# A change to a kernel

A Trainium2 kernel in raw Bass. Each change is traced through the code before it is run; then its result is given, and at the end why.

## The inputs

From the reference program:

~~~python
D_MODEL = 1024
BATCH = 1
SEQ = 1024
DEPTH = 1
CHUNK = 64
N_META = 16
BLOCK = 128
HEAD_DIM = 64
SWA_WINDOW = 128
SWA_WIN_CHUNKS = SWA_WINDOW // CHUNK
SWA_Q_HEADS = 8
SWA_KV_HEADS = 2
SWA_GROUP = SWA_Q_HEADS // SWA_KV_HEADS
SWA_WIDTH = SWA_Q_HEADS * HEAD_DIM
SWA_KV_WIDTH = SWA_KV_HEADS * HEAD_DIM
FOX_HEADS = 8
FOX_WIDTH = FOX_HEADS * HEAD_DIM
RMS_EPS = 1e-6
ATTN_SCALE = HEAD_DIM ** -0.5
NEG_INF = -1e30
IN_SPLITS = (SWA_WIDTH, SWA_KV_WIDTH, SWA_KV_WIDTH, SWA_WIDTH,
             FOX_WIDTH, FOX_WIDTH, FOX_WIDTH, FOX_WIDTH, FOX_HEADS,
             D_MODEL, D_MODEL)
D_IN = sum(IN_SPLITS)
kernel_name = "hybrid_swa_sink_fox_gated_block"
_drawn_inputs = setup_inputs
def setup_inputs(seed: int = 0) -> dict:
    key = jax.random.key(seed)
    ks = jax.random.split(key, 12)
    f32 = jnp.float32
    x = jax.random.normal(ks[0], (BATCH, SEQ, D_MODEL), f32)
    meta_tokens = jax.random.normal(ks[1], (N_META, D_MODEL), f32)
    g_pre = 1.0 + 0.1 * jax.random.normal(ks[2], (DEPTH, D_MODEL), f32)
    w_in = jax.random.normal(ks[3], (DEPTH, D_MODEL, D_IN), f32) * D_MODEL ** -0.5
    b_forget = 3.0 + 0.5 * jax.random.normal(ks[4], (DEPTH, FOX_HEADS), f32)
    b_gate = 0.1 * jax.random.normal(ks[5], (DEPTH, 2, D_MODEL), f32)
    sinks = 0.5 * jax.random.normal(ks[6], (DEPTH, SWA_KV_HEADS, SWA_GROUP), f32)
    w_up_swa = jax.random.normal(ks[7], (DEPTH, SWA_WIDTH, D_MODEL), f32) * SWA_WIDTH ** -0.5
    w_up_fox = jax.random.normal(ks[8], (DEPTH, FOX_WIDTH, D_MODEL), f32) * FOX_WIDTH ** -0.5
    w_out = jax.random.normal(ks[9], (DEPTH, D_MODEL, D_MODEL), f32) * D_MODEL ** -0.5
    g_post = 1.0 + 0.1 * jax.random.normal(ks[10], (DEPTH, D_MODEL), f32)
    return {"x": x, "meta_tokens": meta_tokens, "g_pre": g_pre, "w_in": w_in,
            "b_forget": b_forget, "b_gate": b_gate, "sinks": sinks,
            "w_up_swa": w_up_swa, "w_up_fox": w_up_fox, "w_out": w_out, "g_post": g_post}
def setup_inputs(seed=0):
    import zlib
    import numpy as np
    out = dict(_drawn_inputs(seed))
    spreads = {}
    factors = {}
    for name, (base, spread) in spreads.items():
        noise = np.random.default_rng([zlib.crc32(name.encode()), seed]).standard_normal(out[name].shape)
        drawn = base * np.exp(spread * noise) if base else spread * noise
        out[name] = __import__('jax').numpy.asarray(drawn.astype(out[name].dtype))
    for name, factor in factors.items():
        out[name] = (out[name] * factor).astype(out[name].dtype)
    return out
~~~

## The kernel

This version passes the check below. Parts that the changes do not touch are left out, as marked.

~~~python
from contextlib import ExitStack
import numpy as np
import concourse.bass as bass
from concourse import mybir
F32 = mybir.dt.float32
F32R = mybir.dt.float32r
BF16 = mybir.dt.bfloat16
ALU = mybir.AluOpType
ACT = mybir.ActivationFunctionType
P = 128
D_MODEL = 1024
SEQ = 1024
N_META = 16
LENGTH = SEQ + N_META
HEAD = 64
HEADS = 8
CHUNK = 64
KT = D_MODEL // P
HK = KT // 2
NQ = SEQ // P
NK = NQ + 1
BANK = 512
EPS = 1e-6
SCALE = HEAD ** -0.5
MASK = -1e30
BIG = 3e38
PAIRS = 4
# ... lines 28 to 47 left out
SLOTS_A = 4
FILL = 4
OPS = 7
PRODUCT_BANKS = 6
# ... lines 52 to 58 stand in the diff
PROB_RING = 3
FIRST_SLOT = 2
UNITS = (((0,), (1, 4), (2, 3)), ((0,), (1,), (2,), (3,), (4,), (5, 8), (6, 7)))
REC_UNITS = ((4, 5, 6, 7, 7), (2, 3, 3, 4, 4))
# ... lines 63 to 75 left out
def plain_steps():
# ... lines 77 to 79 left out
        kind, j = PLAIN[e]
        st = dict(kind="project", name=PLAIN[e], entry=e, c=c, t0=TOKENS[c][0], w=TOKENS[c][1], k=count["chunk"])
# ... lines 82 to 84 left out
        st = dict(kind="drain", ch=ch)
# ... lines 86 to 94 left out
    def values(e):
        groups = []
        for x, tiles in enumerate((range(0, 4), range(4, 8), range(8, 9))):
            who = ("act", "dve")[count["group"] % 2]
            count[who] += 1
            groups.append(dict(g=count["group"], who=who, n=count[who], tiles=list(tiles), use=count["stage"]))
            count["group"] += 1
            count["stage"] += 1
        return dict(kind="values", entry=e, name=PLAIN[e], groups=groups)
# ... lines 104 to 107 left out
    steps.append(dict(kind="u_square", n=0))
# ... lines 109 to 156 left out
    for n in range(NQ + 1):
        who = ("act", "dve")[count["group"] % 2] if n < NQ else "dve"
        count[who] += 1
        steps.append(dict(kind="tokens", n=n, g=count["group"], who=who, done=count[who], use=count["stage"]))
# ... lines 161 to 235 left out
def attention_steps():
# ... lines 237 to 239 left out
        return dict(kind=kind, j=j, q=q, i=tiles[0], u=u, tiles=unit_tiles(q, tiles), last=tiles == UNITS[q][-1])
    def score(i):
        return item("score", i)
    def trans(i):
        return item("trans", i)
    def item(kind, i):
        return dict(kind=kind, i=i, j=i % PAIRS, t=i // PAIRS)
# ... lines 247 to 253 left out
    for u, (j, q, tiles) in enumerate(units):
        last = tiles == UNITS[q][-1]
        x = u % per
        steps.append(dict(kind="tile", j=j, q=q, i=tiles[0], u=u, tiles=unit_tiles(q, tiles)))
# ... lines 258 to 268 left out
        if slot:
            steps.append(score(next_item))
        for kind, back in (("acc", 1), ("values", LAG)):
# ... lines 272 to 278 left out
        steps += [x for x in closes if x["kind"] == "den"]
        if unvalued is not None:
            steps.append(dict(kind="pv_swa", t=unvalued))
            unvalued = None
        if untransposed is not None:
            steps.append(trans(untransposed))
            if untransposed % PAIRS == PAIRS - 1:
                unvalued = untransposed // PAIRS
        steps += [x for x in closes if x["kind"] != "den"]
        if last:
            closing.append((u + 2, [dict(kind="den", j=j, q=q)]))
# ... lines 290 to 302 left out
        if j == PAIRS - 1:
            for at, part, c0, c1 in SPLIT_TURNS:
                if x == at:
                    steps.append(dict(kind="split_y", s=part, c0=c0, c1=c1))
            if x == per - 1:
                steps.append(dict(kind="split_y", s=2 * PAIRS - 1, c0=0, c1=1))
    for kind, back in (("values", 2), ("acc", 1), ("values", 1)):
        steps.append(of_unit(kind, len(units) - back))
    for _, extra in closing:
        steps += extra
    steps.append(dict(kind="split_y", s=2 * PAIRS - 1, c0=1, c1=2))
# ... lines 314 to 321 stand in the diff
        if st["kind"] == "split_y":
            st["n"] = splits
            splits += 1
    return steps, uses, units
def merge_steps():
# ... lines 327 to 330 left out
    for n, (d, b, c) in enumerate(order):
        steps.append(dict(kind="up", d=d, b=b, c=c, n=n))
# ... lines 333 to 339 left out
        if (b, c) == (1, 0) and 2 <= d < 2 + HK:
            steps.append(dict(kind="split_out", k=d - 2))
    steps += [dict(kind="split_out", k=k) for k in range(HK, KT)]
    for n in range(NQ):
        steps.append(dict(kind="out", n=n))
    return steps, {x: n for n, x in enumerate(order)}, pairs
def build(nc, x, meta_tokens, g_pre, w_in, b_forget, b_gate, sinks, w_up_swa, w_up_fox, w_out, g_post,
# ... lines 347 to 351 left out
    steps_c, ms_uses, units = attention_steps()
# ... lines 353 to 358 left out
    wus_v = w_up_swa.rearrange("o (g k p) c -> (o g) p k c", g=2, p=HEAD)
# ... lines 360 to 368 left out
    with ExitStack() as ctx:
        def sb(name, shape, dt=F32, on=ctx):
            return on.enter_context(nc.sbuf_tensor(name, shape, dt))
        def sem(name):
            return ctx.enter_context(nc.semaphore(name))
        PS = ctx.enter_context(nc.psum_tensor("PS", [P, 8, BANK], F32))
        ident = sb("ident", [P, P])
        ones = sb("ones", [P, HEAD])
# ... lines 377 to 386 left out
        den = sb("den", [P, PROB_RING, 2])
# ... lines 388 to 395 left out
        uB2_hi = sb("uB2_hi", [P, HK, BANK], F32R, on=ph1)
        uB2_lo = sb("uB2_lo", [P, HK, BANK], F32R, on=ph1)
        early = ExitStack()
        uB1_hi = sb("uB1_hi", [P, HK, BANK], F32R, on=early)
        uB1_lo = sb("uB1_lo", [P, HK, BANK], F32R, on=early)
# ... lines 401 to 512 left out
        wo_hi = sb("wo_hi", [P, HK, D_MODEL], F32R, on=ph3)
        early_raw = ExitStack()
        wo_raw = sb("wo_raw", [P, HK, D_MODEL], on=early_raw)
        early_raw.close()
        wo_lo = sb("wo_lo", [P, HK, D_MODEL], F32R, on=ph3)
# ... lines 518 to 575 left out
        folded = sem("folded")
# ... lines 577 to 586 left out
        ms_filled = sem("ms_filled")
        ms_freed = {"dve": sem("ms_freed_dve"), "act": sem("ms_freed_act")}
        far_ready = sem("far_ready")
        swa_max = sem("swa_max")
        swa_sink = sem("swa_sink")
# ... lines 592 to 599 stand in the diff
        acc_done = {"pool": sem("acc_done_pool"), "dve": sem("acc_done_dve")}
        rec_done = sem("rec_done")
        fox_y = sem("fox_y")
        y_hi_ready = sem("y_hi_ready")
# ... lines 604 to 630 left out
        def w_source(slot, kind, j):
            if kind in ("qs", "zs"):
                base = COL_QA if kind == "qs" else COL_ZA
                return [(slot[:, :, g * HEAD:(g + 1) * HEAD],
                         w_v[:, :, base + (j + PAIRS * g) * HEAD:base + (j + PAIRS * g + 1) * HEAD])
# ... lines 636 to 642 left out
        for e, (kind, j) in enumerate(PLAIN):
# ... lines 644 to 651 left out
        for st in steps_a:
# ... lines 653 to 659 left out
        for st in steps_a:
            if st["kind"] == "values":
                for g in st["groups"]:
                    group_owner[g["g"]] = (group_freed[g["who"]], g["n"])
            elif st["kind"] == "columns":
                group_owner[st["g"]] = (group_freed[st["who"]], st["n"])
            elif st["kind"] == "tokens":
                group_owner[st["g"]] = (group_freed[st["who"]], st["done"])
# ... lines 668 to 672 left out
        def u_part(low, k, t0, w):
            if t0 + w <= HALF:
                return (uA_lo if low else uA_hi)[:, k, t0:t0 + w]
            if k < HK:
                return (uB1_lo if low else uB1_hi)[:, k, t0 - HALF:t0 - HALF + w]
            return (uB2_lo if low else uB2_hi)[:, k - HK, t0 - HALF:t0 - HALF + w]
        def u_group(low, n, half):
            if n <= 4:
                c0, r = (0, N_META) if n == 0 else (N_META + (n - 1) * P, P)
                return (uA_lo if low else uA_hi)[:, HK * half:HK * half + HK, c0:c0 + r]
# ... lines 683 to 686 left out
        def bank4(bank, r):
            return PS[:, bank, :].rearrange("p (k t) -> p k t", k=4)[:, :, 0:r]
        def bank_of(k):
            return U_RING + k % 4
        B11 = [z[:, 0:HK, N_META:HALF] for z in (uA_hi, uA_lo)]
        B21 = [z[:, HK:KT, N_META:HALF] for z in (uA_hi, uA_lo)]
# ... lines 693 to 698 left out
        def product(p, name):
            return PS[:, at[p, name] % PRODUCT_BANKS, :]
        def op_source(p, name):
# ... lines 702 to 704 left out
            return slot[:, 0:HK, :] if name[2] == "1" else slot[:, HK:KT, :]
        RESULT = {"A12": (0, 0), "S3": (1, 1), "S4": (0, 1), "A22": (1, 0)}
        results, fold_n, n_fold, n_sum, n_use = {}, {}, 0, 0, 0
        consumed_n = finished_n = 0
        last_sums = []
        for i, (p, name) in enumerate(prods):
            if name == "S2":
                n_fold += 1
                fold_n[p, "U2"] = n_fold
            if name == "S3":
                n_fold += 1
                fold_n[p, "U3"] = n_fold
            if name in RESULT:
                who, half = RESULT[name]
                kind, j = COUPLES[p][who]
                r = dict(p=p, name=name, kind=kind, j=j, half=half, entry=who)
                n_fold += 1
                fold_n[p, name] = r["fold"] = n_fold
# ... lines 723 to 726 left out
                if name == "S3":
                    n_fold += 1
                    fold_n[p, "U4"] = n_fold
# ... lines 730 to 738 left out
        def product_freed(p, name):
            if name == "A11":
                return e1_ready, p + 1
            return folded, fold_n[p, {"S2": "U2", "S1": "U4", "S3": "U3"}.get(name, name)]
# ... lines 743 to 747 left out
            return (consumed, r["consumed"]) if r["kind"][0] == "g" else (finished, r["finished"])
        def q_column(kind, j):
            return q_scale[:, j:j + 1] if kind == "qs" else q_scale[:, PAIRS:PAIRS + 1]
# ... lines 751 to 756 stand in the diff
                engine.wait_ge(ms_freed[who], v)
        fin_n = {}
        for st in steps_c:
            if st["kind"] == "fin":
                fin_n[st["j"], st["q"]] = len(fin_n) + 1
        Y_SPLITS = sum(1 for st in steps_c if st["kind"] == "split_y")
        SWA_SPLITS = 1 + max(st["n"] for st in steps_c if st["kind"] == "split_y" and st["s"] < PAIRS)
        FOX_LOADS, FIRST_LOADS = 12, 11
        MAX_LOADS, MAX_ROWS = 3, HEAD + 2
        ITEMS = PAIRS * NQ
        CONST_LOADS = 4
        ALL_CLEARED = 17
        T_ORDER = (0, 2, 1, 3)
        first_preps = sum(1 for st in steps_a if st["kind"] == "prep")
        columns_freed = next(st["n"] for st in steps_a if st["kind"] == "columns")
# ... lines 772 to 777 stand in the diff
            if st["kind"] == "acc" and (st["q"], st["i"]) != (1, 0):
                for h in range(2):
                    n = 2 * st["u"] + h
                    acc_by[n] = "dve" if h and st["q"] and st["i"] <= 4 else "pool"
# ... lines 782 to 792 left out
        def stage_a_free(engine, n):
            if n >= SLOTS_A:
                engine.wait_ge(staged_a[n % SLOTS_A], 16 * (n // SLOTS_A))
        def stage_b_free(engine, n):
            if n >= SLOTS_B:
                engine.wait_ge(staged_b[n % SLOTS_B], 16 * (n // SLOTS_B))
        def stage_a_stored(engine, n):
            for s in range(SLOTS_A):
                engine.wait_ge(staged_a[s], 16 * sum(1 for x in range(n) if x % SLOTS_A == s))
        def stage_b_stored(engine, n):
            for s, v in enumerate(uses_b(n)):
                engine.wait_ge(staged_b[s], 16 * v)
        def prep_waits(engine, i):
            p, name = prods[i]
            if i < OPS - 1:
                engine.wait_ge(chunk_done, last_chunk[LATE_KF + i // 2] + 1)
            elif i < OPS:
                engine.wait_ge(transposed, tokens_done)
            elif i >= OPS:
                engine.wait_ge(product_done, i - OPS + 1)
            if name[0] == "S":
                engine.wait_ge(sums_ready, 4 * p + {"S1": 1, "S2": 2, "S3": 3, "S4": 4}[name])
            else:
                engine.wait_ge(*couple_target[p, 0 if name[1] == "1" else 1])
        def store_halves(queue, n, who, before):
            for x in range(2):
                cols = slice(x * BANK, (x + 1) * BANK)
                queue.wait_ge(result_ready[who], before + x + 1)
                queue.dma_start(out_v[n][:, cols], result[:, n % 2, cols]).then_inc(out_stored[n % 2], 16)
        def natural(n):
            return PS[:, 2 * (n % 4):2 * (n % 4) + 2, :].rearrange("p a b -> p (a b)")
        def load_queries_fox(queue, j, done, t0, t1, ready=None):
# ... lines 825 to 833 left out
            for h, row in enumerate((HEAD, 0)):
                queue.dma_start(QB[n][row:row + 1, h, cols].bitcast(F32),
                                max_dram[2 * j + h, t0:t1].rearrange("(o t) q -> o (t q)", o=1)).then_inc(done, 16)
        def load_keys_fox(queue, j, done, c0, c1):
            n, cols = j % 2, slice(c0, c1)
# ... lines 839 to 851 left out
        def _(sp):
# ... lines 853 to 879 left out
            def load_maxima(head):
# ... lines 881 to 891 left out
                sp.dma_start(max_k[HEAD:MAX_ROWS].bitcast(F32), neg_c_dram[:, head, :]).then_inc(max_loaded, 16)
# ... lines 893 to 907 left out
            with nc.allow_non_contiguous_dma(reason="small constants"):
# ... lines 909 to 924 left out
                for st in steps_a:
# ... lines 926 to 942 left out
                    elif st["kind"] == "tokens":
                        t0, r = token_rows(st["n"])
                        sp.wait_ge(group_freed[st["who"]], st["done"])
# ... lines 946 to 948 left out
                    elif st["kind"] == "values":
                        v = vd[0]
                        for g in st["groups"]:
                            n, tiles = g["use"], g["tiles"]
                            sp.wait_ge(group_freed[g["who"]], g["n"])
# ... lines 954 to 1055 left out
                sp.wait_ge(folded, n_fold)
                for st in steps_c:
# ... lines 1058 to 1071 left out
                    elif kind == "load_keys":
                        j, part = st["j"], st["part"]
                        sp.wait_ge(tile_done, 2 * st["u"])
                        c0, c1 = {None: (0, LENGTH), 0: (0, 5 * P), 1: (5 * P, LENGTH)}[part]
                        load_keys_fox(sp, j, fox_first[1] if part == 0 else fox_loaded[j], c0, c1)
# ... lines 1077 to 1083 left out
                        load_up(st["d"])
                    elif kind == "score" and st["j"] == PAIRS - 1 and st["t"] + 2 < NQ:
                        sp.wait_ge(ms_filled, st["ms"] + 1)
                        load_queries(st["t"] + 2)
# ... lines 1088 to 1094 stand in the diff
                for m in range(1, 4):
                    load_tanh(m)
                sp.wait_ge(fox_y, 2 * PAIRS)
                for k in range(HK):
# ... lines 1099 to 1105 left out
                for k in range(HK, KT):
                    sp.dma_start(wo_raw_late[:, k - HK, :], wo_v[:, k, :]).then_inc(wo_loaded[k], 16)
# ... lines 1108 to 1114 left out
        def _(pool):
# ... lines 1116 to 1125 left out
            for st in steps_a:
# ... lines 1127 to 1143 left out
                elif kind == "u_square" and st["n"] in POOL_GAINS:
# ... lines 1145 to 1148 left out
                    nc.gpsimd.tensor_tensor(x_all[:, n, :], x_all[:, n, :], g_pre_row[:, :],
                                            ALU.mult).then_inc(x_gained, 1)
# ... lines 1151 to 1157 left out
            for st in steps_c:
                kind = st["kind"]
                if kind == "norm":
# ... lines 1161 to 1163 left out
                    nc.gpsimd.tensor_tensor(probs[:, b, :, 0:W_SWA], probs[:, b, :, 0:W_SWA], scale,
                                            ALU.mult).then_inc(swa_normed, 1)
                elif kind == "acc":
                    j, q, i, u = st["j"], st["q"], st["i"], st["u"]
                    f = 2 * j + q
                    if i == 0 and f >= 2:
                        pool.wait_ge(ms_filled, den_ms[f - 2] + 1)
# ... lines 1171 to 1210 left out
        def _(act):
# ... lines 1212 to 1227 left out
            for st in steps_a:
# ... lines 1229 to 1285 left out
                elif kind == "drain" and "use" in st:
# ... lines 1287 to 1289 left out
                    nc.scalar.activation(stage_a[:, n % SLOTS_A, 0:ch["w"]], PS[:, bank_of(ch["k"]), 0:ch["w"]],
                                         ACT.Copy).then_inc(high_ready, 1)
                elif kind == "values":
                    for g in st["groups"]:
                        if g["who"] == "act":
                            n, w = g["use"], P * len(g["tiles"])
# ... lines 1296 to 1298 left out
                            nc.scalar.activation(stage_a[0:r, n % SLOTS_A, 0:w].bitcast(F32),
                                                 PS[0:r, g["g"] % V_RING, 0:w],
# ... lines 1301 to 1309 left out
            for i, (p, name) in enumerate(prods):
                if name == "A11":
# ... lines 1312 to 1314 left out
                    if p >= 2:
                        act.wait_ge(folded, fold_n[p - 2, "A12"])
                    act.wait_ge(product_done, i + 1)
                    nc.scalar.activation(e1[:, p % 2, :], product(p, name), ACT.Copy).then_inc(e1_ready, 1)
                if i in results:
# ... lines 1320 to 1322 left out
                    act.wait_ge(folded, r["fold"])
# ... lines 1324 to 1332 left out
                if i in turns:
# ... lines 1334 to 1337 left out
                    nc.scalar.activation(max_rows[:, j % 2, :], PS[0:2 * NQ, MAX_BANK, 0:P],
# ... lines 1339 to 1341 left out
            for st in steps_c:
                kind = st["kind"]
                if kind == "tile":
                    j, u = st["j"], st["u"]
                    for h in range(2):
# ... lines 1347 to 1351 left out
                        for i, at_, r0, w, keys, masked, shift in st["tiles"]:
                            ins = nc.scalar.activation(p_fox[0:keys, n % PT_RING, at_:at_ + w],
                                                       PS[0:keys, S_BANKS[n % S_RING], at_:at_ + w], ACT.Exp,
                                                       bias=neg_c_col[0:keys, i, 2 * j + h:2 * j + h + 1], scale=1.0)
                        ins.then_inc(fox_exp, 1)
                elif kind == "exp":
                    i, b = st["i"], st["i"] % PROB_RING
                    act.wait_ge(swa_max, i + 1)
                    act.wait_ge(ms_freed["dve"], ms_uses[score_ms[i]][1])
# ... lines 1361 to 1363 left out
                    for g in range(2):
                        nc.scalar.activation(probs[:, b, g, :], probs[:, b, g, :], ACT.Exp, bias=neg_max[:, b, g:g + 1],
                                             scale=-1.0, accum_out=den[:, b, g:g + 1]).then_inc(swa_exp, 1)
                elif kind == "trans" and st["who"] == "act":
# ... lines 1368 to 1374 stand in the diff
                    f = 2 * st["j"] + st["q"]
                    if f:
                        act.wait_ge(fox_y, f)
                    act.wait_ge(ms_filled, st["ms"] + 1)
                    nc.scalar.activation(den_row[:, :], PS[:, MS_BANKS[st["ms"] % 2], :],
                                         ACT.Copy).then_inc(ms_freed["act"], 1)
                elif kind == "split_y":
# ... lines 1382 to 1391 stand in the diff
                    split_up(st["d"], st["half"])
            for st in steps_d:
                kind = st["kind"]
                if kind == "split_up":
# ... lines 1396 to 1404 left out
                elif kind == "split_out":
                    k = st["k"]
                    act.wait_ge(wo_loaded[k], 16)
                    if k < HK:
                        nc.scalar.activation(wo_hi[:, k, :], wo_raw[:, k, :], ACT.Copy).then_inc(wo_hi_ready, 1)
                    else:
                        nc.scalar.activation(wo_hi_late[:, k - HK, :], wo_raw_late[:, k - HK, :],
# ... lines 1412 to 1430 left out
        def _(dve):
# ... lines 1432 to 1436 left out
            def root(base, n):
                b, h, t = (stat[:, base + x, n:n + 1] for x in (1, 2, 3))
                link(nc.vector.reciprocal(t, h))
                link(nc.vector.scalar_tensor_tensor(out=t, in0=t, scalar=b, in1=h, op0=ALU.mult, op1=ALU.add))
# ... lines 1441 to 1466 left out
            for st in steps_a:
                kind = st["kind"]
                if kind == "u_var":
                    n = st["n"]
                    dve.wait_ge(x_squared, n + 1)
                    nc.vector.tensor_scalar(stat[:, 1, n:n + 1], stat[:, 0, n:n + 1], 0.25 / D_MODEL, 0.25 * EPS,
                                            ALU.mult, ALU.add).then_inc(var_ready, 1)
# ... lines 1474 to 1476 left out
                elif kind == "u_norm":
# ... lines 1478 to 1482 left out
                    if n in POOL_GAINS:
                        dve.wait_ge(x_gained, POOL_GAINS.index(n) + 1)
                        nc.vector.tensor_scalar(x_all[:, n, :], x_all[:, n, :], stat[:, 3, n:n + 1], None,
                                                ALU.mult).then_inc(x_normed, 1)
                        continue
                    nc.vector.scalar_tensor_tensor(out=x_all[0:r, n, :], in0=x_all[0:r, n, :],
                                                   scalar=stat[0:r, 3, n:n + 1], in1=g_pre_row[0:r, :], op0=ALU.mult,
                                                   op1=ALU.mult).then_inc(x_normed, 1)
# ... lines 1491 to 1517 left out
                elif kind == "values":
                    for g in st["groups"]:
                        if g["who"] == "dve":
                            n, w = g["use"], P * len(g["tiles"])
# ... lines 1522 to 1524 left out
                            nc.vector.tensor_copy(stage_a[0:r, n % SLOTS_A, 0:w].bitcast(F32),
                                                  PS[0:r, g["g"] % V_RING, 0:w]).then_inc(group_freed["dve"], 1)
# ... lines 1527 to 1540 left out
                elif kind == "forget" and st["t"] == 0:
# ... lines 1542 to 1544 left out
                    nc.vector.tensor_scalar(neg_sink[:, :], sink[:, :], -1.0, None, ALU.mult).then_inc(cleared, 1)
# ... lines 1546 to 1550 left out
                    nc.vector.scalar_tensor_tensor(out=f_e[:, :], in0=f_x[:, :], scalar=-1.0, in1=f_x[:, :],
                                                   op0=ALU.mult, op1=ALU.max).then_inc(f_step, 1)
# ... lines 1553 to 1624 left out
            nc.vector.memset(max_q[HEAD:MAX_ROWS].bitcast(F32), 1.0).then_inc(max_table, 1)
# ... lines 1626 to 1628 left out
            for i, (p, name) in enumerate(prods):
# ... lines 1630 to 1643 left out
                if name == "S2":
                    if p == 0:
                        stage_a_stored(dve, count_a["stage"])
                    if p:
                        dve.wait_ge(folded, fold_n[p - 1, "S4"])
                    dve.wait_ge(e1_ready, p + 1)
                    dve.wait_ge(product_done, i + 1)
                    nc.vector.tensor_tensor(u2[:, :], e1[:, p % 2, :], product(p, name), ALU.add).then_inc(folded, 1)
                elif name == "S3":
                    dve.wait_ge(folded, fold_n[p, "U2"])
                    dve.wait_ge(product_done, i + 1)
                    nc.vector.tensor_tensor(u3[:, :], u2[:, :], product(p, name), ALU.add).then_inc(folded, 1)
                r = results.get(i)
                if r:
# ... lines 1658 to 1660 left out
                    if name != "A12":
                        dve.wait_ge(folded, fold_n[p, "U4" if name == "S4" else "U3"])
                    partial = {"A12": e1[:, p % 2, :], "S3": u3[:, :], "S4": u2[:, :], "A22": u3[:, :]}[name]
                    src = z_tmp[:, r["tmp"], :]
                    nc.vector.tensor_tensor(src, partial, product(p, "S1" if name == "S3" else name),
                                            ALU.add).then_inc(folded, 1)
# ... lines 1667 to 1677 left out
                if name == "S3":
                    nc.vector.tensor_tensor(u2[:, :], u2[:, :], product(p, "S1"), ALU.add).then_inc(folded, 1)
                n = r["use"]
                if kind[0] == "q":
# ... lines 1682 to 1684 left out
                    nc.vector.scalar_tensor_tensor(out=stage_b[:, (n + 1) % SLOTS_B, :], in0=src,
                                                   scalar=q_column(kind, r["j"]), in1=hi.bitcast(F32), op0=ALU.mult,
                                                   op1=ALU.subtract).then_inc(finished, 1)
                elif kind[0] == "z":
                    dst = stage_b[:, n % SLOTS_B, :].bitcast(F32)
                    dve.wait_ge(consumed, r["consumed"])
                    nc.vector.scalar_tensor_tensor(out=dst, in0=dst, scalar=1.0, in1=src, op0=ALU.add,
                                                   op1=ALU.mult).then_inc(finished, 1)
            dve.wait_ge(folded, n_fold)
# ... lines 1694 to 1701 left out
            for st in steps_c:
                kind = st["kind"]
                if kind == "score":
                    i, b, a = st["i"], st["i"] % PROB_RING, st["t"] % 2
                    dve.wait_ge(ms_filled, st["ms"] + 1)
                    if i == PAIRS:
                        dve.wait_ge(far_ready, NQ + 1)
                    if i >= 2:
                        dve.wait_ge(ms_freed["dve"], ms_uses[score_ms[i - 2]][1])
                    if i >= PROB_RING:
                        dve.wait_ge(ms_filled, trans_ms[i - PROB_RING] + 1)
# ... lines 1713 to 1720 left out
                    for g in range(2):
                        hh = st["j"] + PAIRS * g
                        nc.vector.tensor_tensor_reduce(probs[:, b, g, 0:W_SWA],
                                                       PS[:, MS_BANKS[st["ms"] % 2], g * W_SWA:(g + 1) * W_SWA],
                                                       bias, -steepness(hh), neg_sink[:, hh:hh + 1], ALU.add, ALU.min,
                                                       neg_max[:, b, g:g + 1]
                                                       ).then_inc(ms_freed["dve"] if g else swa_max, 1)
                elif kind == "norm":
                    i, b = st["i"], st["i"] % PROB_RING
                    dve.wait_ge(swa_exp, 2 * (i + 1))
                    if i >= PROB_RING:
                        dve.wait_ge(swa_normed, i - PROB_RING + 1)
                    nc.vector.reciprocal(rec[:, b, :], den[:, b, :]).then_inc(swa_rec, 1)
                elif kind == "trans" and st["who"] == "dve":
# ... lines 1735 to 1750 stand in the diff
                    (i, at_, r0, w, keys, masked, shift), = st["tiles"]
                    c0 = r0 - BANK * q
                    dst = acc[0:keys, f % 2, 1, c0:c0 + w]
                    other = p_fox[:, (n - 2) % PT_RING, :] if i == 1 else dst
                    if i == 1 and f >= 2:
                        dve.wait_ge(ms_filled, den_ms[f - 2] + 1)
# ... lines 1757 to 1761 left out
                elif kind == "rec":
                    f, c = 2 * st["j"] + st["q"], st["c"]
                    cols = slice(P * c, P * (c + 1))
                    dve.wait_ge(ms_freed["act"], ms_uses[den_ms[f]][1])
                    nc.vector.reciprocal(den_row[:, cols], den_row[:, cols]).then_inc(rec_done, 1)
                elif kind == "fin":
                    j, q = st["j"], st["q"]
                    f = 2 * j + q
                    yy = y[:, PAIRS + j, BANK * q:BANK * (q + 1)]
                    dve.wait_ge(rec_done, 4 * (f + 1))
                    dve.wait_ge(z_loaded[PAIRS + j], 16)
                    link(nc.vector.scalar_tensor_tensor(out=den_row[:, :], in0=den_row[:, :], scalar=0.5, in1=yy,
                                                        op0=ALU.mult, op1=ALU.mult))
                    dve.wait_ge(fox_valued, last_unit[j, q] + 1)
                    nc.vector.tensor_tensor(yy, PS[:, Y_BANKS[f % 2], :], den_row[:, :], ALU.mult).then_inc(fox_y, 1)
                elif kind == "split_y":
                    s, cols = st["s"], slice(BANK * st["c0"], BANK * st["c1"])
# ... lines 1779 to 1781 left out
            for st in steps_d:
                kind = st["kind"]
                if kind == "up":
# ... lines 1785 to 1788 left out
                    nc.vector.scalar_tensor_tensor(out=tanh_g[:, m % 4, b, :], in0=tanh_g[:, m % 4, b, :], scalar=1.0,
                                                   in1=PS[:, UP_BANK[d % 2, b, c], :], op0=ALU.add,
                                                   op1=ALU.mult).then_inc(gated, 1)
                elif kind == "merge":
# ... lines 1793 to 1795 left out
                    nc.vector.scalar_tensor_tensor(out=m_lo[:, d, tok], in0=tanh_g[:, (2 * d + c) % 4, 0, :],
                                                   scalar=0.5, in1=m_hi[:, d, tok].bitcast(F32), op0=ALU.mult,
                                                   op1=ALU.subtract).then_inc(m_ready, 1)
                elif kind == "split_out":
                    k = st["k"]
                    dve.wait_ge(wo_hi_ready, k + 1)
                    lo, rw, hi = ((wo_lo[:, k, :], wo_raw[:, k, :], wo_hi[:, k, :]) if k < HK else
                                  (wo_lo_late[:, k - HK, :], wo_raw_late[:, k - HK, :], wo_hi_late[:, k - HK, :]))
                    nc.vector.tensor_tensor(lo, rw, hi.bitcast(F32), ALU.subtract).then_inc(wo_ready, 1)
                elif kind == "out":
                    n = st["n"]
                    dve.wait_ge(out_squared, 2 * n + 1)
                    if n == NQ - 1:
                        dve.wait_ge(out_stored[n % 2], 16 * (n // 2))
                        nc.vector.tensor_tensor(result[:, n % 2, 0:BANK], natural(n)[:, 0:BANK], g_post_row[:, 0:BANK],
                                                ALU.mult).then_inc(result_scaled, 1)
                    link(nc.vector.tensor_scalar(stat[:, 9, n:n + 1], stat[:, 4, n:n + 1], 0.25 / D_MODEL,
                                                 0.25 * EPS, ALU.mult, ALU.add))
                    dve.wait_ge(out_squared, 2 * n + 2)
                    nc.vector.scalar_tensor_tensor(out=stat[:, 5, n:n + 1], in0=stat[:, 8, n:n + 1],
                                                   scalar=0.25 / D_MODEL, in1=stat[:, 9, n:n + 1], op0=ALU.mult,
                                                   op1=ALU.add).then_inc(out_var, 1)
                    if n == NQ - 1:
                        nc.vector.tensor_tensor(result[:, n % 2, BANK:], natural(n)[:, BANK:], g_post_row[:, BANK:],
                                                ALU.mult).then_inc(result_scaled, 1)
# ... lines 1821 to 1824 left out
                    if n == NQ - 1:
                        dve.wait_ge(again_loaded[n % AGAIN_RING], 16 * (n // AGAIN_RING + 1))
                        for x in range(2):
                            cols = slice(x * BANK, (x + 1) * BANK)
                            dve.wait_ge(result_scaled, n + 2 + x)
                            nc.vector.scalar_tensor_tensor(out=result[:, n % 2, cols], in0=result[:, n % 2, cols],
                                                           scalar=stat[:, 7, n:n + 1],
                                                           in1=x_again[:, n % AGAIN_RING, cols], op0=ALU.mult,
# ... lines 1833 to 1836 left out
                    for x in range(1 if n < NQ - 2 else 2):
                        cols = slice(0, D_MODEL) if n < NQ - 2 else slice(x * BANK, (x + 1) * BANK)
                        nc.vector.scalar_tensor_tensor(out=result[:, n % 2, cols], in0=natural(n)[:, cols],
                                                       scalar=stat[:, 7, n:n + 1], in1=g_post_row[:, cols],
                                                       op0=ALU.mult, op1=ALU.mult).then_inc(result_scaled, 1)
        @block.tensor
        def _(pe):
# ... lines 1844 to 1862 left out
            for st in steps_a:
# ... lines 1864 to 1925 left out
                elif kind == "values":
                    pe.wait_ge(*drained[last_chunk[st["entry"]]])
                    for g in st["groups"]:
                        free_bank_of(g["g"])
                        for x, i in enumerate(g["tiles"]):
                            r = min(P, LENGTH - P * i)
                            ins = pe.transpose(PS[0:r, g["g"] % V_RING, x * P:(x + 1) * P], v_t[:, P * i:P * i + r],
                                               ident[:, :])
                        ins.then_inc(transposed, 1)
                elif kind == "columns":
                    pe.wait_ge(neg_c_ready, 1)
                    free_bank_of(st["g"])
                    for i in range(NK):
                        r = min(P, LENGTH - P * i)
                        ins = pe.transpose(PS[0:r, st["g"] % V_RING, i * HEADS:(i + 1) * HEADS],
                                           neg_c_rows[:, P * i:P * i + r], ident[0:HEADS, 0:HEADS])
                    ins.then_inc(transposed, 1)
            def denominators(st):
                f, k = 2 * st["j"] + st["q"], st["ms"]
                for h in range(2):
                    pe.wait_ge(*acc_free[2 * last_unit[st["j"], st["q"]] + h])
                ms_wait(pe, k)
                for h in range(2):
                    ins = pe.matmul(PS[h * HEAD:(h + 1) * HEAD, MS_BANKS[k % 2], :], ones[:, :],
                                    acc[:, f % 2, h, :], start=True, stop=True)
                ins.then_inc(ms_filled, 1)
            for i, (p, name) in enumerate(prods):
                pe.wait_ge(op_ready, i + 1)
                if i == 0:
                    for who in ("act", "dve"):
                        pe.wait_ge(group_freed[who], count_a[who])
# ... lines 1957 to 1964 left out
                for k in range(HK):
                    ins = three(product(p, name), ops[:, i % OPS, 0, k, :], ops[:, i % OPS, 1, k, :], hi[:, k, :],
                                lo[:, k, :], k == 0, k == HK - 1)
                ins.then_inc(product_done, 1)
                if i in turns:
                    j = turns[i]
                    pe.wait_ge(max_rounded, j + 1)
                    pe.transpose(PS[0:2 * NQ, MAX_BANK, 0:P], neg_max_r[:, j % 2, :].bitcast(F32),
                                 ident[:, :]).then_inc(max_turned, 1)
                for st in maxima.get(i, []):
# ... lines 1975 to 1983 left out
                    bank = PS[:, MAX_BANK + n % MAX_RING, :]
                    pe.matmul(bank[:, 0:w], max_q[0:MAX_ROWS, t * P:(t + 1) * P], max_k[0:MAX_ROWS, c0:c0 + w],
                              start=True, stop=True).then_inc(max_scored, 1)
            for st in steps_c:
                kind = st["kind"]
                if kind == "score":
                    i, j, t, k = st["i"], st["j"], st["t"], st["ms"]
                    if i == 0:
                        pe.wait_ge(swa_loaded, 16 * 2)
                        pe.wait_ge(halves_cleared, 3)
                        pe.wait_ge(folded, n_fold)
                    pe.wait_ge(q_swa_loaded[t % 2], 48 * (t // 2 + 1))
                    ms_wait(pe, k)
                    bank = PS[:, MS_BANKS[k % 2], :]
# ... lines 1998 to 2001 left out
                    ins.then_inc(ms_filled, 1)
                elif kind == "tile":
                    j, q, i, u = st["j"], st["q"], st["i"], st["u"]
                    n = j % 2
                    if u == 0:
                        pe.wait_ge(max_reduced, n_maxima)
                        pe.wait_ge(max_copied, PAIRS)
                        pe.wait_ge(folded, fold_n[N_COUPLES - 1, "A12"])
                    if i == 0 and q == 0:
                        if j < 2:
                            pe.wait_ge(fox_first[j], 16 * FIRST_LOADS)
                        else:
                            pe.wait_ge(fox_loaded[j], 16 * FOX_LOADS)
                        pe.wait_ge(halves_cleared, 3 + 2 * n)
                    elif i == 0 and j < 2:
                        pe.wait_ge(fox_loaded[j], 16 * FOX_LOADS)
                    for h in range(2):
# ... lines 2019 to 2021 left out
                        for i, at_, r0, w, keys, masked, shift in st["tiles"]:
                            tok, kk = slice(r0, r0 + w), slice(P * i, P * i + keys)
                            bank = PS[0:keys, S_BANKS[x % S_RING], :]
# ... lines 2025 to 2031 left out
                elif kind == "values":
                    j, q, i, u = st["j"], st["q"], st["i"], st["u"]
                    f = 2 * j + q
                    if u == 0:
                        pe.wait_ge(folded, n_fold)
# ... lines 2037 to 2041 left out
                    for k, (i, at_, r0, w, keys, masked, shift) in enumerate(st["tiles"]):
                        c0 = r0 - BANK * q
                        for h in range(2):
                            ins = pe.matmul(PS[h * HEAD:(h + 1) * HEAD, Y_BANKS[f % 2], c0:c0 + w],
                                            VF[j % 2][0:keys, i, h * HEAD:(h + 1) * HEAD],
# ... lines 2047 to 2049 left out
                elif kind == "den":
# ... lines 2051 to 2054 left out
                elif kind == "trans":
                    i, k = st["i"], st["ms"]
                    pe.wait_ge(swa_normed, i + 1)
                    ms_wait(pe, k)
                    for x, cols in enumerate((slice(0, A_ROWS), slice(A_ROWS, W_SWA))):
                        for g in range(2):
                            ins = pe.transpose(PS[0:cols.stop - cols.start, MS_BANKS[k % 2],
                                                  (2 * x + g) * P:(2 * x + g + 1) * P], probs[:, i % PROB_RING, g, cols],
                                               ident[:, :])
                    ins.then_inc(ms_filled, 1)
                elif kind == "pv_swa":
                    t = st["t"]
                    for i in range(PAIRS * t + 2, PAIRS * t + PAIRS):
                        who, v = ms_uses[trans_ms[i]]
                        pe.wait_ge(ms_freed[who], v)
# ... lines 2070 to 2084 stand in the diff
                    d, b, c = st["d"], st["b"], st["c"]
                    s = d % UP_SLOTS
                    tok = slice(c * BANK, (c + 1) * BANK)
                    pe.wait_ge(up_ready, 2 * d + b + 1)
                    if st["n"] == 2:
# ... lines 2090 to 2096 stand in the diff
                            pe.wait_ge(fox_y, 2 * PAIRS)
                    else:
                        pe.wait_ge(gated, up_number[d - 2, b, c] + 1)
                    for k in range(PAIRS):
                        ins = three(PS[:, UP_BANK[d % 2, b, c], :], up_hi[s][:, PAIRS * b + k, :],
# ... lines 2102 to 2104 left out
                elif kind == "out":
# ... lines 2106 to 2114 left out
                    for k, half in order:
# ... lines 2116 to 2119 left out
                        hi, lo = ((wo_hi[:, k, cols], wo_lo[:, k, cols]) if k < HK else
                                  (wo_hi_late[:, k - HK, cols], wo_lo_late[:, k - HK, cols]))
                        dst = PS[:, 2 * (n % 4) + half, :]
# ... lines 2123 to 2160 left out
~~~

## The check

Each version is built for the chip and then run in the instruction-level simulator with its race detector on. The run must end, and the outputs must be finite and agree with the reference within bounds. A version can fail by a data race, a semaphore race, a deadlock, NaN or inf, wrong values, a read of memory that it has not written, or a refusal by the build. The simulator fills memory that was never written with NaN and refuses most reads of bytes that still belong to an earlier tile. The race detector takes semaphore waits and drains, with what follows from them, as order. Queue order serves between TensorE's matmuls and transposes, except in the row-tile case below; on another engine it does not order a compute instruction's write after an earlier compute instruction's read, whatever the distance. It also counts as data races, when nothing orders them, two engines on one PSUM bank and 32-partition quadrant, reads included; two matmuls from different row tiles of one tiling mode into one bank and quadrant; and two Pool instructions in which different Q7 cores both read or both write the same 16 partitions, the cores being counted from each operand's start partition. A wait on an engine's compute instruction covers its earlier compute instructions. Most reads of SBUF or PSUM bytes last written under another tensor's name are refused, padding included.

## Change 1, to the kernel above

~~~diff
--- before.py
+++ after.py
@@ -52,7 +52,7 @@
 SLOTS_B = 6
 MAX_BANK, MAX_RING = 6, 2
 MAX_START, MAX_PER_HEAD = 13, 11
-S_BANKS, MS_BANKS, Y_BANKS, Y_SWA_BANK = (6, 7, 4), (0, 5), (1, 2), 3
+S_BANKS, MS_BANKS, Y_BANKS = (6, 7, 4, 3), (0, 5), (1, 2)
 S_RING = len(S_BANKS)
 PT_RING = 6
 LAG = 2
@@ -314,8 +314,8 @@
     assert not split_ups and next_item == ITEMS and unvalued is None and unnormed is None and untransposed is None and normed is None
     uses, count, splits = [], {"dve": 0, "act": 0}, 0
     for st in steps:
-        if st["kind"] in ("score", "trans", "den"):
-            st["who"] = "dve" if st["kind"] == "score" or st["kind"] == "trans" and st["i"] % 2 else "act"
+        if st["kind"] in ("score", "trans", "den", "pv_swa"):
+            st["who"] = "dve" if st["kind"] in ("score", "pv_swa") or st["kind"] == "trans" and st["i"] % 2 else "act"
             st["ms"] = len(uses)
             count[st["who"]] += 1
             uses.append((st["who"], count[st["who"]]))
@@ -592,8 +592,6 @@
         swa_exp = sem("swa_exp")
         swa_rec = sem("swa_rec")
         swa_normed = sem("swa_normed")
-        swa_valued = sem("swa_valued")
-        swa_y = sem("swa_y")
         tile_done = sem("tile_done")
         fox_exp = sem("fox_exp")
         fox_valued = sem("fox_valued")
@@ -751,6 +749,11 @@
         last_unit = {(j, q): u for u, (j, q, tiles) in enumerate(units)}
         Q0, Q1 = slice(0, HEAD), slice(HEAD, P)
         PER = len(units) // PAIRS
+        def items_valued(engine, t):
+            engine.wait_ge(ms_filled, pv_ms[t] + 1)
+        def items_gated(engine, t):
+            who, v = ms_uses[pv_ms[t]]
+            engine.wait_ge(ms_freed[who], v)
         def ms_wait(engine, n):
             if n >= 2:
                 who, v = ms_uses[n - 2]
@@ -772,6 +775,7 @@
         turns = {i + 2: st["head"] // 2 for i, sts in maxima.items() for st in sts if st["final"] and st["head"] % 2}
         score_ms = {st["i"]: st["ms"] for st in steps_c if st["kind"] == "score"}
         trans_ms = {st["i"]: st["ms"] for st in steps_c if st["kind"] == "trans"}
+        pv_ms = {st["t"]: st["ms"] for st in steps_c if st["kind"] == "pv_swa"}
         den_ms = {2 * st["j"] + st["q"]: st["ms"] for st in steps_c if st["kind"] == "den"}
         acc_by, acc_before, acc_free, acc_total = {}, {}, {}, {"pool": 0, "dve": 0}
         for st in steps_c:
@@ -1088,7 +1092,7 @@
                 sp.wait_ge(tile_done, 2 * len(units))
                 sp.wait_ge(ms_filled, den_ms[2 * PAIRS - 2] + 1)
                 load_tanh(0)
-                sp.wait_ge(swa_valued, NQ)
+                items_valued(sp, NQ - 1)
                 for d in range(EARLY_UPS, UP_SLOTS):
                     load_up(d)
                 sp.wait_ge(ms_filled, den_ms[2 * PAIRS - 1] + 1)
@@ -1368,7 +1372,7 @@
                     i = st["i"]
                     act.wait_ge(ms_filled, st["ms"] + 1)
                     if i >= PAIRS:
-                        act.wait_ge(swa_valued, st["t"])
+                        items_valued(act, st["t"] - 1)
                     nc.scalar.activation(p_t[:, :, st["j"], :], PS[:, MS_BANKS[st["ms"] % 2], :].rearrange(
                         "p (x q) -> p x q", q=P), ACT.Copy).then_inc(ms_freed["act"], 1)
                 elif kind == "den":
@@ -1382,10 +1386,10 @@
                     s, cols = st["s"], slice(BANK * st["c0"], BANK * st["c1"])
                     act.wait_ge(fox_valued, PER * (PAIRS - 1))
                     if s < PAIRS:
-                        act.wait_ge(swa_y, HK * st["c1"])
+                        items_gated(act, HK * st["c1"] - 1)
                     else:
                         if s < PAIRS + 2:
-                            act.wait_ge(swa_y, NQ)
+                            items_gated(act, NQ - 1)
                         act.wait_ge(fox_y, fin_n[s - PAIRS, st["c1"] - 1])
                     nc.scalar.activation(y_hi[:, s, cols], y[:, s, cols], ACT.Copy).then_inc(y_hi_ready, 1)
                 elif kind == "split_up":
@@ -1735,16 +1739,17 @@
                     i = st["i"]
                     dve.wait_ge(ms_filled, st["ms"] + 1)
                     if i >= PAIRS:
-                        dve.wait_ge(swa_valued, st["t"])
+                        items_valued(dve, st["t"] - 1)
                     nc.vector.tensor_copy(p_t[:, :, st["j"], :], PS[:, MS_BANKS[st["ms"] % 2], :].rearrange(
                         "p (x q) -> p x q", q=P)).then_inc(ms_freed["dve"], 1)
                 elif kind == "pv_swa":
                     t = st["t"]
                     yy = y[:, 0:PAIRS, t * P:(t + 1) * P]
                     dve.wait_ge(z_loaded[t // 2], 16)
-                    dve.wait_ge(swa_valued, t + 1)
-                    nc.vector.scalar_tensor_tensor(out=yy, in0=PS[:, Y_SWA_BANK, :].rearrange("p (j q) -> p j q", j=PAIRS),
-                                                   scalar=0.5, in1=yy, op0=ALU.mult, op1=ALU.mult).then_inc(swa_y, 1)
+                    items_valued(dve, t)
+                    nc.vector.scalar_tensor_tensor(out=yy, in0=PS[:, MS_BANKS[st["ms"] % 2], :].rearrange(
+                        "p (j q) -> p j q", j=PAIRS), scalar=0.5, in1=yy, op0=ALU.mult,
+                                                   op1=ALU.mult).then_inc(ms_freed["dve"], 1)
                 elif kind == "acc" and acc_by.get(2 * st["u"] + 1) == "dve":
                     q, u = st["q"], st["u"]
                     f, n = 2 * st["j"] + q, 2 * u + 1
@@ -2070,15 +2075,14 @@
                     if t == 0:
                         pe.wait_ge(folded, n_fold)
                         pe.wait_ge(v_swa_loaded, 16 * 4)
-                    else:
-                        pe.wait_ge(swa_y, t)
+                    ms_wait(pe, st["ms"])
                     for x, (v, w) in enumerate(((v_a, A_ROWS), (v_b, P))):
                         for g in range(2):
-                            ins = pe.matmul(PS[g * HEAD:(g + 1) * HEAD, Y_SWA_BANK, :],
+                            ins = pe.matmul(PS[g * HEAD:(g + 1) * HEAD, MS_BANKS[st["ms"] % 2], :],
                                             v[0:w, t, g * HEAD:(g + 1) * HEAD],
                                             p_t[0:w, 2 * x + g].rearrange("p j q -> p (j q)"),
                                             start=x == 0, stop=x == 1)
-                    ins.then_inc(swa_valued, 1)
+                    ins.then_inc(ms_filled, 1)
             for st in steps_d:
                 kind = st["kind"]
                 if kind == "up":
@@ -2090,7 +2094,7 @@
                         denominators(last_den)
                     if d < 2:
                         pe.wait_ge(fox_exp, 2 * len(units))
-                        pe.wait_ge(swa_y, NQ)
+                        items_gated(pe, NQ - 1)
                         pe.wait_ge(y_split, (SWA_SPLITS, Y_SPLITS - 1 + c)[b])
                         if b:
                             pe.wait_ge(ms_freed["act"], ms_uses[last_den["ms"]][1])
~~~

### Trace

1. The diff, in order.
- `S_BANKS` goes from (6, 7, 4) to (6, 7, 4, 3), so `S_RING` is 4. `Y_SWA_BANK` is gone.
- `pv_swa` becomes a use of the `MS_BANKS` (0, 5) ring, owned by "dve".
- `swa_valued` and `swa_y` are removed.
- `items_valued` waits on `ms_filled`; `items_gated` waits on the owner's `ms_freed`; `pv_ms` maps t to its ms number.
- SP's load of late up-weights, and the ACT and DVE `trans` steps (`p_t` reuse), take `items_valued`.
- ACT's `split_y` takes `items_gated`.
- The DVE gate reads `MS_BANKS[st["ms"] % 2]` and increments `ms_freed["dve"]`.
- PE's `pv_swa` uses `ms_wait`, writes the ms bank and increments `ms_filled`.
- PE's first `up` steps take `items_gated(pe, NQ - 1)`.

2. Numbering of the ms ring. `uses` is appended in list order. PE walks the same list, and each of score, trans, den and `pv_swa` does one `then_inc(ms_filled, 1)`. Use k therefore fills at `ms_filled` = k+1. The last den is issued in the `up` loop through `denominators(last_den)`. It comes from `closing` at the end of the list, after every `pv_swa` (the assert `unvalued is None` holds), so it is numbered last and issued last. The counts agree.

3. Freed counts. DVE does one `ms_freed["dve"]` per score (at g=1), per odd trans, and now per `pv_swa`, in list order. `count["dve"]` counts exactly those. ACT's count covers even trans and den only. `exp` waits `ms_uses[score_ms[i]][1]`, a lookup that includes the new increments. No stale constant remains in the printed lines.

4. Reuse of banks 0 and 5. For use k, `ms_wait(pe, st["ms"])` waits for the owner of k-2. Example: pv at k, trans at k+1, score at k+2. The pv writes bank k%2 after use k-2 was read. The score at k+2 waits for the DVE gate of pv k. Reader and writer of one bank are ordered, and use k-1 lies in the other bank. The two pv groups are in separate partition halves, each opened by `start=x == 0`, so no group in one quadrant clears another.

5. `p_t` reuse. Before PE reads it for t, PE waits for trans of items 4t+2 (ACT) and 4t+3 (DVE); the counts of each engine cover items 4t and 4t+1. In the other direction, trans for i >= 4 waits `items_valued(…, t-1)`, raised by the last pv matmul. The Trainium skill's page on TensorE says matmuls complete in program order, so this covers the earlier three as well. Closed.

6. Can the smaller ring deadlock? After pv t the list has a trans, whose `ms_wait` concerns the use before the pv. The next score needs DVE's gate. DVE reaches the gate in list order, needing `z_loaded[t // 2]` and the pv fill, as before. DVE's in-order queue already held later scores behind that gate. At the tail, pv 7 is gated within `steps_c`, while `up` waits for it before the last den; that gate does not depend on the last den. No cycle appears.

7. The gate's operands are PSUM fp32 as `in0` and SBUF `y` as `in1`, with one PSUM tensor input. The form is legal, and `split_y` on ACT waits for `ms_freed["dve"]` of pv 2*2-style counts `HK * c1 - 1` (3 or 7), the same items as the old `swa_y` 4 or 8.

8. Now bank 3 in the score ring. Tile u, half h uses number x = 2u+h. Before: x = 0..5 gave banks 6, 7, 4, 6, 7, 4. After: x = 0..3 gives 6, 7, 4, 3, and x = 4 gives 6. Who used bank 3 earlier? `product(p, name)` is `PS[:, at[p, name] % PRODUCT_BANKS, :]` with six banks, 0 to 5, read by ACT (A11) and DVE (folds).

9. Which product holds bank 3 last? The couples carry kinds q, z and g: from the input splits, 4 qs, 4 zs, 4 fox queries, 4 fox gates, 16 output gate tiles. That is 32 tiles, 16 couples, 112 products at seven a couple, taking `at` as the product's position (its definition is left out). The last seven products have indices 105 to 111, in banks 3, 4, 5, 0, 1, 2, 3. Bank 3 then holds product 111, the very last one, whose fold is DVE's final read of a product bank.

10. What does PE wait for before tile 0? `pe.wait_ge(folded, fold_n[N_COUPLES - 1, "A12"])`, not `n_fold`. Bank 4 holds index 106, which this wait fits if that is the last couple's A12. The users of the other banks wait for everything: score 0 (banks 0, 5) and values 0 (banks 1, 2) have `pe.wait_ge(folded, n_fold)`, and so had the old bank-3 user, `pv_swa` at t = 0. The tile path, which now takes bank 3, has only the A12 threshold.

11. Does a full wait on PE precede x = 3? Units per head pair: 3+7 = 10, so 40 units, and 32 items. `FIRST_SLOT = 2`, so score 0 comes at u = 2. Values 0 comes with `LAG = 2`, also at u = 2. Tiles 0 and 1 thus precede both `n_fold` waits, and x = 3 is tile 1, h = 1.

12. Could `fox_exp` order it? ACT's Exp comes after ACT's product loop, which waits `folded` up to `r["fold"]` for the results. With a ring of 3, x = 3 would wait for an exp; with a ring of 4 the first such wait is at x = 4. The three lines 2019-2021 are left out; a wait of the form x >= `S_RING` leaves x = 3 free. PE's program order behind product 111 does not order it after DVE's read of that product.

13. Other waits at tile 0: `fox_first[0]`, `halves_cleared`, `max_reduced`, `max_copied`. The increments of `halves_cleared` are left out. If they follow DVE's `dve.wait_ge(folded, n_fold)`, the race is closed by accident. Score 0 waits both `halves_cleared` 3 and `folded` n_fold, and tile 0 has its own A12 wait; both would be superfluous in that case. The printed lines favour clears that happen earlier.

14. The end of bank 3's life: `up` with d < 2 waits `fox_exp` 2*len(units), so every Exp read is over before the up banks are written. Closed.

15. Weighing. The ms ring change holds in counts, bank reuse and order. The weak place is tile 1, h = 1, writing bank 3 while DVE may still be folding the last product from it; only the A12 fold is awaited. The Trainium skill's PSUM page calls two engines on one bank and quadrant a collision, and the overwrite is also an unordered write after read. The forecast is a data race on bank 3, subject to the unseen clears.

Verdict before the run: it fails with a data race (chance of passing: 27 in 100).

### Result

The version failed with a data race.

~~~text
PsumBankConflict: PSUM bank conflict (core 0): DVE READ(PS) and the earlier PE WRITE(PS) both use PSUM bank 3, partitions 0-31, and nothing orders them: the earlier instruction is PE instruction #2421 and engine DVE is only synchronized with PE instructions through #2404.
Prior Instruction I-7956 :  PE Matmult out=[dt.float32@PS_set+1936:[[4096, 16], [1, 16]]] in=[dt.float32r@QB0_set+1520:[[2048, 128], [1, 16]], dt.float32r@KB0_set+1552:[[2080, 128], [1, 16]]] start_tensor_calc=False stop_tensor_calc=False tile_size=(128, 32) tile_position=(0, 0) 
Current Instruction I-4229 : DVE TensorTensor wait:S[folded]>=108 out=[dt.float32@z_tmp_set+512:[[1024, 128], [1, 512]]] in=[dt.float32@u3_set:[[512, 128], [1, 512]], dt.float32@PS_set+1536:[[4096, 128], [1, 512]]] op=AluOpType.add  update:S[folded]++1
~~~

## Trying a fix

Step 15 found this fault: the PE matmul on QB0 and KB0 is tile 1, h = 1 (x = 3), writing bank 3; the DVE add of u3, waiting for folded 108, reads it unordered. That tile needs folded at n_fold; tile 0 can keep its A12 wait.

~~~diff
--- before.py
+++ after.py
@@ -2013,4 +2013,6 @@
                         pe.wait_ge(max_copied, PAIRS)
                         pe.wait_ge(folded, fold_n[N_COUPLES - 1, "A12"])
+                    elif u == 1:
+                        pe.wait_ge(folded, n_fold)
                     if i == 0 and q == 0:
                         if j < 2:
~~~

The wait at u == 1 puts every fold, and so DVE's read of bank 3, before the first score written there. DVE folds in a loop ahead of its steps_c, after products PE has already issued, so no cycle is likely. Score 0 and values 0 wait for the same count. The remaining risk is a second fault in the left-out ring waits or in the renumbered ms uses, which the trace found consistent. Chance of passing: 85 in 100.

The patched version passed the check.

The pass confirms that tile 1's wait for `n_fold` orders the bank-3 write after the last fold, and that tile 0 can keep its A12 wait; the patched version was not run on a chip. The patch cures the fault and keeps the whole change. It gives up a possible overlap: h = 0 of tile 1, in bank 4, now waits too.

## Why change 1 failed

The deciding rule is in the message: two engines on one PSUM bank and partitions need an order between them. In the passing kernel x = 3 went to bank 6, and the first later user of the shared bank, `pv_swa` at t == 0, waited for `folded` at `n_fold`.

A chip could be harmed too: by the code, an early score write can replace product values still to be folded. This was not run on a chip.

The trace in hindsight. Steps 8 to 11 decided it, and their conclusions hold. Step 9 rested on the left-out definition of `at`; the message's bank 3 and wait of 108 fit it. Step 11 inferred from the left-out slot lines that tiles 0 and 1 come before score 0. Step 12 guessed the ring wait in left-out lines, and step 13 left the place of the `halves_cleared` increments open. The failing run settles that none of the waits before tile 1, h = 1 covers the last fold. The patched version supports steps 2 to 6, on the ms ring, in the simulator.

To carry over. When a PSUM bank is added to a ring, find its last access by another engine in the preceding phase and the first trip that reaches the new slot, then check that the writer's waits before that trip cover that access, directly or through another engine; a wait that the bank's former user made later in the queue does not serve.
